# A change to a kernel

A Trainium2 kernel in raw Bass. Each change is traced through the code before it is run; then its result is given, and at the end why.

## The inputs

From the reference program:

~~~python
D_MODEL = 1024
BATCH = 1
SEQ = 128
DEPTH = 2
DEC_BATCH = 1
DEC_SEQ = 256
PAST_LEN = 128
GRID_W = 64
N_RG = (DEPTH + 1) // 2
N_GLA = DEPTH // 2
N_ADA = 6
EPS = 1e-6
D_RNN = D_MODEL
CONV_W = 4
CONV_LEFT = 2
RG_BLOCKS = 16
RG_BW = D_RNN // RG_BLOCKS
RG_C = 8.0
GLA_HEADS = 4
GLA_DK = D_MODEL // 2 // GLA_HEADS
GLA_DV = D_MODEL // GLA_HEADS
GLA_QK = GLA_HEADS * GLA_DK
GLA_V = GLA_HEADS * GLA_DV
GLA_RANK = 16
GLA_TAU = 16.0
GLA_CHUNK = 64
GLA_IN = 2 * GLA_QK + 2 * GLA_V + 2 * GLA_RANK
PEER_HEADS = 8
PEER_NKEYS = 128
PEER_N = PEER_NKEYS * PEER_NKEYS
PEER_DKEY = 256
PEER_HALF = PEER_DKEY // 2
PEER_TOPK = 16
PEER_BLOCK = 128
kernel_name = 'hybrid_rglru_gla_peer_diffusion_step'
~~~

The reference program's inputs, by name, type and shape:

~~~text
x_prompt: float32 [1, 128, 1024]
x_sample: float32 [1, 256, 1024]
state_rglru: float32 [1, 1, 2, 1024]
state_gla: float32 [1, 1, 2, 4, 128, 256]
c: float32 [1, 1024]
c_ctx: float32 [1024]
norm1_g: float32 [2, 1024]
norm2_g: float32 [2, 1024]
ada_w: float32 [2, 1024, 6144]
ada_b: float32 [2, 6144]
peer_wq: float32 [2, 1024, 2048]
peer_k1: float32 [2, 8, 128, 128]
peer_k2: float32 [2, 8, 128, 128]
peer_u: float32 [2, 16384, 1024]
peer_v: float32 [2, 16384, 1024]
rg_w_in: float32 [1, 1024, 2048]
rg_conv_w: float32 [1, 4, 1024]
rg_conv_b: float32 [1, 1024]
rg_wa: float32 [1, 2, 16, 64, 64]
rg_ba: float32 [1, 2, 1024]
rg_wi: float32 [1, 2, 16, 64, 64]
rg_bi: float32 [1, 2, 1024]
rg_lambda: float32 [1, 2, 1024]
rg_w_out: float32 [1, 1024, 1024]
gla_w_in: float32 [1, 1024, 3104]
gla_w_alpha: float32 [1, 2, 16, 512]
gla_b_alpha: float32 [1, 2, 512]
gla_norm_g: float32 [1, 1024]
gla_w_out: float32 [1, 1024, 1024]
final_norm_g: float32 [1024]
~~~

## The kernel

This version passes the check below. Parts that the changes do not touch are left out, as marked.

~~~python
from contextlib import ExitStack
import concourse.bass as bass
from concourse import mybir
P = 128
D = 1024
C = D // P
TP, TS = 128, 256
T = TP + TS
NT = T // P
DEPTH = 2
NMOD = 6
GRID_W = 64
ROWS = TS // GRID_W
EPS_COL = 0
SLABS = 4
SW = 256
PAD_L, PAD_R = 2, 1
WX = T + PAD_L + PAD_R
WPAD = WX + PAD_L + PAD_R
S0 = TP + PAD_L + PAD_R
HEADS, DK, DV = 4, 128, 256
CH = 64
NCH = T // CH
RANK = 16
TAU = 16.0
PH, NK, TOPK = 8, 128, 16
NEXP = NK * NK
NB = NT * PH
US, VS, DS = 8, 12, 8
RG_C = 8.0
GELU_C = 0.7978845608028654
AW = 3120
NEG = -3.0e38
F32 = mybir.dt.float32
U32 = mybir.dt.uint32
ALU = mybir.AluOpType
ACT = mybir.ActivationFunctionType
AX_X = mybir.AxisListType.X
V_COND, V_N1, V_N2, V_ADAB = 0, 16, 32, 48
V_CW, V_CB, V_BA, V_BI, V_LAM, V_H0, V_BAL, V_GNG, V_FG, V_EPS, V_END = (
    144, 176, 184, 200, 216, 232, 248, 256, 264, 272, 273)
SEQ = [("ada", j) for j in range(8)]
# ... lines 43 to 49 left out
PLACE = {item: k for k, item in enumerate(SEQ)}
_more = PLACE["rg_out", 0]
SLOT = [k % (SLABS + 2) if k < _more else 2 + (k - _more) % SLABS for k in range(len(SEQ))]
TURN = [SLOT[:k].count(SLOT[k]) for k in range(len(SEQ))]
BEFORE = [max([i for i in range(k) if SLOT[i] == SLOT[k]], default=None) for k in range(len(SEQ))]
BLOCKS = []
for _l in range(DEPTH):
    BLOCKS += [(_l, _h, _t) for _h in range(PH) for _t in (1, 2)] + [(_l, _h, 0) for _h in range(PH)]
NBLK = len(BLOCKS)
class Stream:
    def __init__(self, tag, w, a, n, rot, rot_end):
# ... lines 61 to 81 left out
        count, last = {"A": 0, "V": 0}, {}
        for k, (name, i, eng, incs) in enumerate(uses + end):
            banks = rot if k < len(uses) else rot_end
            b = banks[(k if k < len(uses) else k - len(uses)) % len(banks)]
# ... lines 86 to 90 left out
            if k == len(uses) - 1:
                self.mixed = dict(count)
        self.stages = [("wal", 0), ("acc", 0)] + [("t", i) for i in range(self.ng)] + [("n", 0), ("n1", 0), ("n2", 0), ("z", 0)]
        self.stages += [("l", i) for i in range(self.ng)] + [("q", i) for i in range(self.ng)] + [("ls", 0)]
        self.stages += [("v", i) for i in heads] + [("cs", 0)] + [("g", i) for i in range(self.ng)] + [("e", 0), ("k3", 0)]
        self.stages += [("kt", i) for i in range(2 * self.nt)] + [("at", i) for i in range(self.nt)]
        for step in plan:
            h = int(step[1])
            self.stages += [("u", (h, i)) for i in range(2 * self.steps)] if step[0] == "u" else [(step[0], h)]
        self.stages += [("w", i) for i in range(self.ng)]
        self.stages += [("n", 1), ("n1", 1), ("n2", 1)] + [("x", i) for i in range(2 * self.nt)]
        self.final = [("acc", 1)] + [("T", i) for i in range(self.ng)] + [("n", 2), ("y", 0)]
STREAMS = [Stream("P", 0, 0, TP, (0, 1), (0, 1)), Stream("S", 1, TP, TS, (2, 3, 4, 5, 6, 7), (2, 3, 4, 5))]
PROMPT, SAMPLE = STREAMS
JOINT = 2
ON = {"PE": ("t", "n", "z", "l", "q", "v", "g", "kt", "at", "u", "o", "m", "w", "x", "T"),
      "ACT": ("wal", "acc", "t", "w", "T", "n", "n2", "l", "ls", "q", "e", "g", "kt", "o", "m", "x"),
      "DVE": ("wal", "t", "T", "w", "n1", "z", "cs", "v", "k3", "at", "u", "m", "y")}
SPECIAL = (16, 17, 18, 19, 20, 21, 22, 23, 24, 25, 40, 41)
AT = {
    "PE": (
        "QQQQQQQQQQQQSSSSSSSSSSSSSSSSSSSSSSSSSSSSSSSSSSSSSSSSSSSSSSSSSSSSSSSSSSSSSSSSSSSSSQQQQQQQQPPPPPPPQPQP"
        "PPPPPPPPPPQPPQPPPPPPPPPPPPPPPQPPQPPPPPQPQPPQQQQQQQQQQSSSSQSQQQQQPPP",
        [0, 0, 26, 27, 58, 59, 90, 91, 122, 123, 154, 155, 256, 256, 256, 256, 260, 267, 268, 268, 268, 268, 268,
         268, 268, 268, 268, 268, 268, 268, 268, 268, 268, 268, 277, 277, 277, 277, 277, 277, 277, 277, 277, 277,
         277, 287, 289, 289, 289, 289, 289, 289, 289, 289, 289, 289, 289, 289, 289, 289, 289, 289, 289, 289, 289,
         289, 289, 289, 289, 289, 289, 290, 294, 294, 294, 294, 297, 304, 304, 304, 304, 308, 309, 311, 312, 314,
         315, 324, 325, 384, 384, 389, 394, 397, 397, 398, 401, 401, 401, 404, 404, 406, 406, 410, 416, 422, 422,
         422, 422, 425, 436, 436, 436, 436, 438, 438, 439, 439, 446, 452, 452, 452, 453, 453, 454, 454, 454, 454,
         455, 468, 468, 468, 468, 468, 470, 471, 485, 491, 499, 499, 499, 504, 504, 532, 533, 535, 536, 539, 540,
         601, 602, 608, 608, 640, 640, 640, 640, 644, 644, 644, 660, 661, 676, 677, 768, 768, 768]),
    "ACT": (
        "SQQQQQQQQQQQQSSSSSSSSSSSSSSSSSSSSSSSSSSSSSSSSSSSSSSSSSSSPQQQQQQQPPPPPPPPQQPPPPPPPQQPPPPPQQPPPPQPQPPP"
        "PQQQQQQQQQQSSQSSSQSQQQQQPPPP",
        [1, 1, 37, 37, 73, 73, 109, 109, 145, 145, 181, 181, 217, 289, 289, 290, 299, 300, 302, 305, 307, 307,
         307, 307, 307, 312, 312, 312, 312, 312, 312, 312, 312, 312, 321, 321, 321, 321, 335, 335, 335, 335, 335,
         335, 335, 336, 340, 340, 340, 341, 345, 348, 352, 352, 352, 352, 352, 356, 357, 359, 361, 361, 373, 374,
         433, 433, 446, 447, 449, 451, 451, 458, 459, 461, 461, 461, 469, 478, 478, 484, 484, 499, 500, 502, 518,
         518, 520, 520, 535, 536, 536, 538, 539, 556, 569, 570, 571, 571, 572, 577, 577, 607, 608, 609, 611, 613,
         613, 685, 685, 685, 685, 721, 721, 733, 733, 734, 734, 734, 734, 751, 752, 769, 770, 787, 864, 864, 864,
         864]),
    "DVE": (
        "STTTTTTTTSSSSSSSSSSSSSSSSSSSSSSSSSSSSSSSSSSSSSSSSSSSSSSSPTTPPPPPPPPPPPPPPPPPPPPPPPPPPPPPPPPPPTTSSSSS"
        "PPP",
        [0, 40, 80, 120, 160, 200, 240, 280, 319, 329, 337, 339, 339, 339, 346, 359, 359, 359, 359, 359, 359,
         364, 377, 379, 379, 379, 379, 379, 379, 379, 379, 379, 379, 379, 379, 379, 379, 379, 379, 379, 379, 379,
         379, 379, 379, 379, 379, 379, 379, 379, 379, 384, 387, 390, 397, 399, 399, 399, 417, 488, 500, 500, 509,
         520, 521, 522, 524, 524, 540, 543, 560, 560, 561, 563, 565, 574, 580, 580, 580, 580, 580, 580, 580, 581,
         600, 600, 600, 603, 603, 620, 624, 640, 640, 760, 760, 809, 820, 820, 820, 821, 959, 959, 959]),
}
def pieces(engine, slots):
    todo = {s.tag: iter([(s.w, name, i) for name, i in s.stages + s.final if name in ON[engine]]) for s in STREAMS}
    todo["Q"] = iter([(w, name, h) for w in (JOINT, 1, 0) for h in range(2 if w == JOINT else 0, PH) for name in ("pq", "ps")])
    todo["T"] = iter([(None, "tops", g) for g in SPECIAL])
    table = [[] for _ in range(slots)]
    turns, at = AT[engine]
    for turn, slot in zip(turns, at, strict=True):
        table[slot].append(next(todo[turn]))
    return table
ACT_SLOTS, DVE_SLOTS = 18, 20
QUERY_AT = {JOINT: 0, 1: PH, 0: 2 * PH}
STAGES = {"PE": pieces("PE", NBLK * TOPK + 1), "ACT": pieces("ACT", ACT_SLOTS * NBLK + 1),
          "DVE": pieces("DVE", DVE_SLOTS * NBLK + 1)}
class Chain:
    def __init__(self, eng, sem):
        self.eng, self.sem, self.n = eng, sem, 0
    def mark(self, ins):
        self.n += 1
        ins.then_inc(self.sem, 1)
        return self.n
    def need(self, n):
        self.eng.wait_ge(self.sem, n)
    def __call__(self, ins):
        self.need(self.mark(ins))
def build(nc, x_t, pos_t, vecs, ident_d, mask_d, iota_d, keys_t, ada_w, peer_wq, peer_u, peer_v, rg_w_in,
          rg_wa, rg_wi, rg_w_out, gla_w_in, w_alpha, state_gla, gla_w_out, y_t, st_rg, st_gla):
    ctx = ExitStack()
    with ctx:
        def sb(name, shape, dt=F32):
            return ctx.enter_context(nc.sbuf_tensor(name, shape, dt))
        sems = {}
        def sem(name):
            if name not in sems:
                sems[name] = ctx.enter_context(nc.semaphore(name))
            return sems[name]
# ... lines 176 to 193 left out
        def part(at, size):
            return big[:, at:at + size]
        def chunks(a):
            return a.rearrange("p (c t) -> p c t", c=C)
# ... lines 198 to 210 left out
        ubuf = [part(i * D, D) for i in range(US)]
        vbuf = [part((US + i) * D, D) for i in range(VS)]
        glab = slab[4:6]
        B = [part(21504 + 2048 * i, 2048) for i in range(9)]
        Q = [B[2][:, 0:D], B[2][:, D:2 * D], B[6][:, 0:D], B[6][:, D:2 * D], B[7][:, 0:D], B[7][:, D:2 * D], B[8][:, 0:D],
# ... lines 216 to 225 left out
        def score_slots(a, nt):
            return [[a[:, (2 * s + half) * nt * NK:(2 * s + half + 1) * nt * NK].rearrange("p (t k) -> p t k", t=nt)
                     for half in range(2)] for s in range(2)]
# ... lines 229 to 265 left out
        rz = sb("rz", [P, 1])
        sc = [sb(f"sc{i}", [P, TOPK]) for i in range(12)]
        nmax = [sb(f"nmax{i}", [P, 1]) for i in range(12)]
        esum = [sb(f"esum{i}", [P, 1]) for i in range(12)]
        idx = [sb(f"idx{i}", [P, TOPK], U32) for i in range(12)]
        dots = [sb(f"dots{i}", [P, TOPK]) for i in range(2)]
        inner = [sb(f"inner{i}", [P, TOPK]) for i in range(2)]
        tanh = [sb(f"tanh{i}", [P, TOPK]) for i in range(2)]
        wts = [sb(f"wts{i}", [P, TOPK]) for i in range(3)]
        def kept(g):
            layer, h, t = BLOCKS[g]
            return 4 + h if t == 0 else g % 4
        psum = ctx.enter_context(nc.psum_tensor("psum", [P, 8 * 512], F32))
# ... lines 279 to 282 left out
        u_in = [sem(f"u_in{i}") for i in range(US)]
        v_in = [sem(f"v_in{i}") for i in range(VS)]
        u_free, v_free = sem("u_free"), sem("v_free")
# ... lines 286 to 289 left out
        SEG = [(0, TP), (TP, T)]
        LOADS = []
# ... lines 292 to 301 left out
        GLAB = [(w, name, i, m) for w, name, i, m in LOADS if m is not None]
        GLAB_AT = {(w, m): k for k, (w, name, i, m) in enumerate(GLAB)}
# ... lines 304 to 306 left out
            def wait_used(k):
                name, j = SEQ[k]
                if name == "ada":
                    sp.wait_ge(sem("ada_used"), j + 1)
                else:
                    sp.wait_ge(sem(name + "_mm"), 2 * j + 2)
            sources = {"rg_in": rg_w_in[0], "rg_out": rg_w_out[0]}
            def stream(first, end):
                for k in range(first, end):
                    name, j = SEQ[k]
                    w = ada_w[j // 24] if name == "ada" else sources[name]
                    n = j % 24 if name == "ada" else (j + 4) % 8 if name == "rg_in" else j
                    if BEFORE[k] is not None:
                        wait_used(BEFORE[k])
                    sp.dma_start(slab[SLOT[k]][:, :, :],
                                 w.rearrange("(c p) n -> p c n", p=P)[:, :, n * SW:(n + 1) * SW]
                                 ).then_inc(slab_in[SLOT[k]], 16)
            def queries(w, h):
                src = peer_wq[0 if w == JOINT else 1].rearrange("(c p) n -> p c n", p=P)
                sp.dma_start(wq[w].rearrange("p (c n) -> p c n", c=C), src[:, :, h * SW:(h + 1) * SW]).then_inc(wq_in, 16)
            def mixer_slab(k):
                w, name, i, m = GLAB[k]
                src, n = (gla_w_out[0], m - 12) if m >= 12 else (gla_w_in[0, :, 0:3 * D], m)
                if k >= 2:
                    uw, uname, ui, um = GLAB[k - 2]
                    sp.wait_ge(sem(STREAMS[uw].tag + "mm"), STREAMS[uw].k[uname, ui] + 1)
                sp.dma_start(glab[k % 2], src.rearrange("(c p) n -> p c n", p=P)[:, :, n * SW:(n + 1) * SW]
                             ).then_inc(glab_in[k % 2], 16)
# ... lines 335 to 362 left out
            sp.wait_ge(sem("y_out"), 64)
            sp.wait_ge(sem("st_rg_out"), 16)
            for i in range(2):
                sp.wait_ge(sem(f"st_gla_out{i}"), 64)
        @block.gpsimd
        def _(pool):
            pool.memset(bd_flat, 0.0).then_inc(sem("bd_zero"), 1)
            pool.memset(ones[:, :], 1.0).then_inc(sem("ones_set"), 1)
            pool.memset(zrow[:, :], 0.0).then_inc(sem("ones_set"), 1)
            u_rows = peer_u.rearrange("l n d -> (l n) d")
            v_rows = peer_v.rearrange("l n d -> (l n) d")
            pool.wait_ge(sem("h_ready"), 32)
            for g, (layer, h, t) in enumerate(BLOCKS):
                if t == 0:
                    pool.wait_ge(sem("idx_p"), PH * layer + h + 1)
                else:
                    pool.wait_ge(sem("idx_s"), 2 * PH * layer + 2 * h + t)
                rows = idx[kept(g)]
                for j in range(TOPK):
                    n = g * TOPK + j
                    if n >= US:
                        pool.wait_ge(u_free, n - US + 1)
                    pool.indirect_dma_start(
                        ubuf[n % US], None, u_rows,
                        bass.IndirectOffsetOnAxis(ap=rows[:, j:j + 1], axis=0)).then_inc(u_in[n % US], 16)
                for j in range(TOPK):
                    n = g * TOPK + j
                    if n >= VS:
                        pool.wait_ge(v_free, n - VS + 1)
                    pool.indirect_dma_start(
                        vbuf[n % VS], None, v_rows,
                        bass.IndirectOffsetOnAxis(ap=rows[:, j:j + 1], axis=0)).then_inc(v_in[n % VS], 16)
        @block.scalar
        def _(act):
            link = Chain(act, sem("act_step"))
            act.dma_start(vec[:, :], vecs).then_inc(vec_in, 16)
            act.dma_start(xT[:, :, :], x_t).then_inc(x_in, 16)
            act.dma_start(chunks(pos_buf), pos_t).then_inc(pos_in, 16)
            act.wait_ge(vec_in, 16)
            act.activation(cond[:, :, :].rearrange("p c s -> p s c"),
                           vec[:, V_COND:V_COND + 16].rearrange("p (s c) -> p s c", s=2),
                           ACT.Silu).then_inc(sem("cond_ready"), 1)
            act.dma_start(ident[:, :], ident_d).then_inc(const_in, 16)
            act.dma_start(iota16[:, :], iota_d).then_inc(const_in, 16)
            act.dma_start(wz[:, :, :], gla_w_in[0].rearrange("(c p) n -> p c n", p=P)[:, :, 3 * D:3 * D + 2 * RANK]
                          ).then_inc(sem("wz_in"), 16)
            act.wait_ge(sem("bd_zero"), 1)
            for kind, w in enumerate((rg_wa, rg_wi)):
                for d in range(2):
                    for half in range(2):
                        act.dma_start(bd[64 * half:64 * half + 64, 2 * d + kind, :, 64 * half:64 * half + 64],
                                      w[0, d].rearrange("(c two) i j -> two i c j", two=2)[half]).then_inc(bd_in, 16)
            link(act.activation(lamv[:, 0, :], vec[:, V_LAM:V_LAM + 2 * C], ACT.Abs))
            act.activation(lamv[:, 1, :], lamv[:, 0, :], ACT.Exp, scale=-1.0).then_inc(sem("lam_exp"), 1)
            def rows(group):
                act.wait_ge(sem("ada_used"), 8 * (group + 1))
                if group:
                    act.wait_ge(sem("ada_cols"), group)
                act.activation(ada_rows, bank[5 + group % 3], ACT.Copy).then_inc(sem("ada_rows"), 1)
            def squares(n):
                for c in range(C):
                    act.wait_ge(sem("x_ev"), C * n + c + 1)
                    act.activation(sq[:, c, :], xT[:, c, :], ACT.Square).then_inc(sem("sq_ready"), 1)
            def deviation(n):
                act.wait_ge(sem("ss_ready"), n + 1)
                act.activation(sd[:, :], bank[4][:, 0:T], ACT.Sqrt, scale=1.0 / D,
                               bias=vec[:, V_EPS:V_EPS + 1]).then_inc(sem("sd_ready"), 1)
            def modulate(n):
                act.wait_ge(sem("gs_ready"), n + 1)
                for c in range(C):
                    if c % 2 == 0:
                        act.wait_ge(sem("xn_ready"), 4 * n + c // 2 + 1)
                    for s, (a, b) in enumerate(SEG):
                        act.activation((hP0 if n else hT)[:, c, a:b], xn[:, c, a:b], ACT.Identity,
                                       scale=gs_of[0][:, n, c, s:s + 1], bias=mods_of[0][:, 3 * n * C + c, s:s + 1]
                                       ).then_inc(sem("h_ready"), 1)
            def queries(w, h):
                width = T if w == JOINT else STREAMS[w].n
                if w == 0 and h == 0:
                    act.wait_ge(sem("st_gla_out0"), 64)
                for half in range(2):
                    act.wait_ge(sem("q_mm"), 2 * (QUERY_AT[w] + h) + half + 1)
                    act.activation(qT[w][half], bank[6 + half][:, 0:width], ACT.Copy).then_inc(sem("q_ev"), 1)
            def scores(w, h):
                nt = NT if w == JOINT else STREAMS[w].nt
                if h >= 2:
                    if w == JOINT:
                        act.wait_ge(sem("idx_s"), 2 * (h - 1))
                        act.wait_ge(sem("idx_p"), h - 1)
                    elif w == 1:
                        act.wait_ge(sem("idx_s"), 2 * PH + 2 * (h - 1))
                    else:
                        act.wait_ge(sem("idx_p"), PH + h - 1)
                for half in range(2):
                    act.wait_ge(sem("s_mm"), 2 * (QUERY_AT[w] + h) + half + 1)
# ... lines 458 to 460 left out
            def mixer(w, name, i):
# ... lines 462 to 465 left out
                def square(dst, first, at):
                    for j in range(s.G):
                        c = first * s.G + j
                        act.wait_ge(ed, at + j + 1)
                        act.activation(dst[:, c, :], xT[:, c, s.a:s.a + n], ACT.Square).then_inc(sem(s.tag + "sq"), 1)
# ... lines 471 to 477 left out
                elif name == "acc":
                    g_end = {(1, 0): 16, (0, 0): 24, (1, 1): 40, (0, 1): 48}[w, i]
                    act.wait_ge(v_free, g_end * TOPK)
                    for k, b in enumerate(acc_banks[w]):
                        act.activation(s.xacc[i][:, k * 512:(k + 1) * 512], bank[b], ACT.Copy
# ... lines 483 to 514 left out
                elif name == "q":
                    act.wait_ge(mm, s.k["q", i] + 1)
                    act.activation(s.qk[:, i * 512:(i + 1) * 512], out, ACT.Copy,
                                   scale=DK ** -0.5 if i < s.ng // 2 else 1.0).then_inc(ea, 1)
                elif name == "e":
                    act.wait_ge(sem(s.tag + "bc"), 2)
                    act.activation(s.la, s.bc, ACT.Exp, scale=1.0 / TAU).then_inc(sem(s.tag + "e"), 1)
                    act.activation(s.kin, s.bc, ACT.Exp, scale=-1.0 / TAU).then_inc(sem(s.tag + "e"), 1)
                    act.wait_ge(sem(s.tag + "dd"), 2)
                    act.activation(s.labs, s.labs, ACT.Exp, scale=1.0 / TAU).then_inc(sem(s.tag + "e"), 1)
                    for d in range(2):
                        last = CH - 1 if d == 0 else 0
                        half = HEADS * n
                        act.activation(s.gdec[:, d * HEADS * s.nch:(d + 1) * HEADS * s.nch],
                                       s.bc[:, d * half:(d + 1) * half].rearrange("p (n i) -> p n i", i=CH)[:, :, last],
                                       ACT.Exp, scale=1.0 / TAU).then_inc(sem(s.tag + "e"), 1)
                elif name == "g":
                    act.wait_ge(mm, s.k["g", i] + 1)
# ... lines 533 to 551 left out
                elif name == "m":
                    act.wait_ge(mm, s.k["m", i] + 1)
                    if i >= 1:
                        act.wait_ge(sem(s.tag + "or"), i)
                    act.activation(s.sd, out[:, 0:n], ACT.Sqrt, scale=1.0 / DV, bias=vec[:, V_EPS:V_EPS + 1]
                                   ).then_inc(ea, 1)
                elif name == "x":
                    act.wait_ge(mm, s.k["x", i] + 1)
                    act.activation(s.xtok[1][:, i * 512:(i + 1) * 512], out, ACT.Copy).then_inc(ea, 1)
            def stages(slot):
                for w, name, i in STAGES["ACT"][slot]:
                    if name == "pq":
                        queries(w, i)
                    elif name == "ps":
                        scores(w, i)
                    else:
                        mixer(w, name, i)
            def rows_of(g):
                r, slot = kept(g), ACT_SLOTS * g
                layer, h, t = BLOCKS[g]
                if t == 0:
                    act.wait_ge(sem("idx_p"), PH * layer + h + 1)
                else:
                    act.wait_ge(sem("idx_s"), 2 * PH * layer + 2 * h + t)
                act.activation(sc[r][:, :], sc[r][:, :], ACT.Exp, bias=nmax[r][:, 0:1], accum_out=esum[r][:, 0:1]
                               ).then_inc(sem("exp_ready"), 1)
                stages(slot + 1)
                act.wait_ge(sem("inner_ready"), g + 1)
                act.activation(tanh[g % 2][:, :], inner[g % 2][:, :], ACT.Tanh, scale=GELU_C
                               ).then_inc(sem("tanh_ready"), 1)
                stages(slot + 2)
                act.wait_ge(sem("w_ready"), g + 1)
                for j in range(TOPK):
                    n = g * TOPK + j
                    if n >= DS:
                        act.wait_ge(v_free, n - DS + 1)
                    act.activation(diag[n % DS][:, :], ident[:, :], ACT.Copy, scale=wts[g % 3][:, j:j + 1]
                                   ).then_inc(sem("diag_ready"), 1)
                    stages(slot + 3 + j)
            squares(0)
            deviation(0)
            rows(0)
            modulate(0)
            act.wait_ge(sem("xpad_zero"), 1)
            for n in range(C):
                act.wait_ge(sem("rg_in_mm"), n + 1)
                act.activation(xpad[:, n, PAD_L:PAD_L + TP], bank[n % 4][:, 0:TP], ACT.Copy)
                act.activation(xpad[:, n, S0 + PAD_L:S0 + PAD_L + TS], bank[n % 4][:, TP:T], ACT.Copy
                               ).then_inc(sem("rg_in_ev"), 1)
            rows(1)
            for d in range(2):
                if d == 1:
                    rows(2)
                for kind, dst, col in ((0, g_a[d], V_BA), (1, g_i[d], V_BI)):
                    for c in range(C):
# ... lines 607 to 613 left out
            for d in range(2):
                if d == 1:
                    act.wait_ge(sem("xr_ready"), C)
                for c in range(C):
                    act.activation(g_b[d][:, c, :], g_a[d][:, c, :], ACT.Tanh, scale=dec4[:, d * C + c:d * C + c + 1]
                                   ).then_inc(sem("rg_tanh"), 1)
                act.wait_ge(sem("rg_tanh"), C * (d + 1))
# ... lines 621 to 645 left out
        def _(pe):
            def wait_slab(k):
                pe.wait_ge(slab_in[SLOT[k]], 16 * (TURN[k] + 1))
# ... lines 649 to 670 left out
            def ada_columns(group):
                pe.wait_ge(sem("ada_rows"), group + 1)
                if group == 0:
                    pe.wait_ge(const_in, 32)
                    pe.wait_ge(sem("sd_ready"), 1)
                else:
                    pe.wait_ge(sem("ada_mod"), group)
                for i in range(4):
                    mm = pe.transpose(bank[4][:, i * P:(i + 1) * P], ada_rows[:, i * P:(i + 1) * P], ident[:, :])
                mm.then_inc(sem("ada_cols"), 1)
            def square_sum(n, c):
                pe.wait_ge(sem("sq_ready"), C * n + c + 1)
                if n == 1 and c == 0:
                    pe.wait_ge(sem("ada_mod"), 6)
                mm = pe.matmul(bank[4][:, 0:T], ones[:, :], sq[:, c, :], start=(c == 0), stop=(c == C - 1))
                if c == C - 1:
                    mm.then_inc(sem("ss_ready"), 1)
            def project(name, n, out, rhs, signal, ready=None, chunks=range(C)):
                k = PLACE[name, n // 2]
                if n % 2 == 0 and chunks[0] == 0:
                    wait_slab(k)
                for c in chunks:
                    if ready is not None:
                        pe.wait_ge(ready[0], ready[1][c])
                    mm = pe.matmul(out, slab[SLOT[k]][:, c, (n % 2) * P:(n % 2 + 1) * P], rhs[:, c, :],
                                   start=(c == 0), stop=(c == C - 1))
                if chunks[-1] == C - 1:
                    mm.then_inc(signal, 1)
# ... lines 699 to 717 left out
            def scores(w, h):
                k = QUERY_AT[w] + h
                pe.wait_ge(keys_in, 16 if w == JOINT else 32)
                table = pkeys[0 if w == JOINT else 1]
                for half in range(2):
                    pe.wait_ge(sem("q_ev"), 2 * k + half + 1)
                    o = (2 * h + half) * NK
                    for t in range(NT if w == JOINT else STREAMS[w].nt):
                        mm = pe.matmul(bank[6 + half][:, t * P:(t + 1) * P], qT[w][half][:, t * P:(t + 1) * P],
                                       table[:, o:o + NK], start=True, stop=True)
                    mm.then_inc(sem("s_mm"), 1)
            def zero_acc(w):
                for b in acc_banks[w]:
                    pe.matmul(bank[b], zrow[0:1, :], zrow[0:1, 0:1].to_broadcast([1, 512]), start=True, stop=True,
                              skip_group_check=True)
            def mixer(w, name, i):
# ... lines 734 to 740 left out
                def slab_of(m):
                    k = GLAB_AT[s.w, m]
                    pe.wait_ge(glab_in[k % 2], 16 * (k // 2 + 1))
                    return glab[k % 2]
                def project(base, rhs):
                    for j in range(G):
                        if j % 2 == 0:
                            weights = slab_of(base + i * G // 2 + j // 2)
                        for c in range(C):
                            mm = pe.matmul(out[:, j * n:(j + 1) * n], weights[:, c, j % 2 * P:(j % 2 + 1) * P],
                                           rhs[:, c, :], start=(c == 0), stop=(c == C - 1), skip_group_check=True)
                    return mm
                if name in ("t", "T"):
                    layer = name == "T"
                    pe.wait_ge(sem(s.tag + "acc"), len(acc_banks[s.w]) * (2 if layer else 1))
                    for j in range(G):
                        c = i * G + j
# ... lines 758 to 845 left out
                mm.then_inc(mm_sem, 1)
            def stages(slot):
                for w, name, i in STAGES["PE"][slot]:
                    if name == "pq":
                        queries(w, i)
                    elif name == "ps":
                        scores(w, i)
                    else:
                        mixer(w, name, i)
            def rows_of(g):
                t = BLOCKS[g][2]
                for j in range(TOPK):
                    n = g * TOPK + j
                    pe.wait_ge(v_in[n % VS], 16 * (n // VS + 1))
                    pe.wait_ge(sem("diag_ready"), n + 1)
                    for half in range(2):
                        mm = pe.matmul(acc[t][:, half * 512:(half + 1) * 512], diag[n % DS][:, :],
                                       vbuf[n % VS][:, half * 512:(half + 1) * 512], start=False, stop=True,
                                       skip_group_check=True)
                    mm.then_inc(v_free, 1)
                    stages(n + 1)
            pe.wait_ge(sem("ones_set"), 2)
# ... lines 868 to 947 left out
        def _(dve):
# ... lines 949 to 989 left out
            def norm(n):
                dve.wait_ge(sem("sd_ready"), n + 1)
                link(dve.reciprocal(rstd[:, :], sd[:, :]))
                for c in range(0, C, 2):
                    dve.tensor_tensor(xn[:, c:c + 2, :], xT[:, c:c + 2, :],
                                      rstd[:, :].unsqueeze(1).to_broadcast([P, 2, T]), ALU.mult
                                      ).then_inc(sem("xn_ready"), 1)
            def top16(two):
# ... lines 998 to 1009 left out
                return last
            def row_tops(g):
                layer, h, t = BLOCKS[g]
                w = JOINT if layer == 0 else 1 if t else 0
                dve.wait_ge(sem("s_ev"), 2 * (QUERY_AT[w] + h + 1))
                table = scores_at[w][h % 2]
                k = t - 1 if w == 1 else t
                link.need(top16([(table[half][:, k, :], work[:, half * NK:(half + 1) * NK], v12[:, half, :],
                                  i12u[:, half, :]) for half in range(2)]))
            def choose(g):
                layer, h, t = BLOCKS[g]
                r = kept(g)
                made = link.mark(dve.tensor_tensor(cand[:, :].rearrange("p (a b) -> p a b", a=TOPK),
                                                   v12[:, 0, :].unsqueeze(2).to_broadcast([P, TOPK, TOPK]),
                                                   v12[:, 1, :].unsqueeze(1).to_broadcast([P, TOPK, TOPK]), ALU.add))
                link.mark(dve.tensor_scalar(i12[:, 0, :], i12u[:, 0, :], float(NK * layer), None, ALU.add))
                link.mark(dve.tensor_copy(i12[:, 1, :], i12u[:, 1, :]))
                link.need(made)
                if t == 0 and layer == 1:
                    dve.wait_ge(sem("w_ready"), 24)
                elif t and g >= 4:
                    last = g - 4 if g < 16 or g >= 28 else 12 + g % 4
                    dve.wait_ge(v_free, (last + 1) * TOPK)
                link.need(top16([(cand[:, :], cand2, sc[r], posu)]))
                link.mark(dve.tensor_scalar(abu[:, 0, :], posu[:, :], 4, None, ALU.logical_shift_right))
                link(dve.tensor_scalar(abu[:, 1, :], posu[:, :], 15, None, ALU.bitwise_and))
                cast = link.mark(dve.tensor_copy(ab[:, :, :], abu[:, :, :]))
                dve.tensor_scalar(nmax[r][:, :], sc[r][:, 0:1], -1.0, None, ALU.mult)
                link.need(cast)
                oh = onehot[:, :].rearrange("p (h j a) -> p h j a", h=2, j=TOPK)
                link(dve.tensor_tensor(oh, ab[:, :, :].unsqueeze(3).to_broadcast([P, 2, TOPK, TOPK]),
                                       iota16[:, :].unsqueeze(1).unsqueeze(1).to_broadcast([P, 2, TOPK, TOPK]),
                                       ALU.is_equal))
                link(dve.tensor_tensor(oh, oh, i12[:, :, :].unsqueeze(2).to_broadcast([P, 2, TOPK, TOPK]), ALU.mult))
                link(dve.tensor_reduce(e12[:, :, :], oh, AX_X, ALU.add))
                if t == 0 and layer == 1:
                    dve.wait_ge(v_free, 24 * TOPK)
                link(dve.scalar_tensor_tensor(idx[r][:, :], e12[:, 0, :], float(NK), e12[:, 1, :], ALU.mult, ALU.add))
                dve.memset(flag[:, :], 0.0).then_inc(sem("idx_s" if t else "idx_p"), 1)
            def mixer(w, name, i):
                s = STREAMS[w]
# ... lines 1051 to 1053 left out
                halves = [slice(0, half), slice(half, 2 * half)]
                def residual(first, layer, row, permuted=False):
                    for j in range(s.G):
                        c = first * s.G + j
                        x, y = xT[:, c, s.a:s.a + n], out[:, j * n:(j + 1) * n]
                        if permuted:
                            x = x.rearrange("p (r w) -> p r w", r=ROWS)
                            y = y.rearrange("p (w r) -> p r w", r=ROWS)
                        dve.scalar_tensor_tensor(x, y, mods_of[layer][:, row * C + c, w:w + 1], x, ALU.mult, ALU.add
                                                 ).then_inc(ed, 1)
# ... lines 1064 to 1135 left out
                elif name == "u":
# ... lines 1137 to 1151 left out
                    else:
# ... lines 1153 to 1158 left out
                        o = d * HEADS * s.nch + h * s.nch + chunk
                        dve.scalar_tensor_tensor(st[:, d, step, :], prev, s.gdec[:, o:o + 1], u, ALU.mult, ALU.add
                                                 ).then_inc(ed, 1)
                elif name == "m":
# ... lines 1163 to 1174 left out
                    ins.then_inc(sem(s.tag + "og"), 1)
            def stages(slot):
                for w, name, i in STAGES["DVE"][slot]:
                    if name == "tops":
                        row_tops(i)
                        choose(i)
                    else:
                        mixer(w, name, i)
            def rows_of(g):
                layer, h, t = BLOCKS[g]
                slot = DVE_SLOTS * g
                x = (PROMPT if t == 0 else SAMPLE).xtok[layer]
                if t == 2:
                    x = x[:, D:2 * D]
                elif t == 1:
                    x = x[:, 0:D]
                dot, inn, r = dots[g % 2], inner[g % 2], kept(g)
                for j in range(TOPK):
                    n = g * TOPK + j
                    dve.wait_ge(u_in[n % US], 16 * (n // US + 1))
                    dve.scalar_tensor_tensor(ubuf[n % US], ubuf[n % US], 1.0, x, ALU.mult, ALU.mult,
                                             accum_out=dot[:, j:j + 1]).then_inc(u_free, 1)
                    stages(slot + 1 + j)
                ahead = g + 2
                look = ahead < NBLK and ahead not in SPECIAL
                dve.wait_ge(u_free, (g + 1) * TOPK)
                link(dve.tensor_tensor(inn[:, :], dot[:, :], dot[:, :], ALU.mult))
                link(dve.tensor_scalar(inn[:, :], inn[:, :], 0.044715, 1.0, ALU.mult, ALU.add))
                dve.tensor_tensor(inn[:, :], inn[:, :], dot[:, :], ALU.mult).then_inc(sem("inner_ready"), 1)
                stages(slot + 17)
                if look:
                    row_tops(ahead)
                stages(slot + 18)
                dve.wait_ge(sem("exp_ready"), g + 1)
                link(dve.reciprocal(rz[:, :], esum[r][:, :]))
                link(dve.tensor_scalar(sc[r][:, :], sc[r][:, :], rz[:, 0:1], 0.5, ALU.mult, ALU.mult))
                link(dve.tensor_tensor(sc[r][:, :], sc[r][:, :], dot[:, :], ALU.mult))
                dve.wait_ge(sem("tanh_ready"), g + 1)
                if g >= 3:
                    dve.wait_ge(sem("diag_ready"), (g - 2) * TOPK)
                dve.scalar_tensor_tensor(wts[g % 3][:, :], tanh[g % 2][:, :], 1.0, sc[r][:, :], ALU.add, ALU.mult
                                         ).then_inc(sem("w_ready"), 1)
                stages(slot + 19)
                if look:
                    choose(ahead)
                stages(slot + 20)
            def peers():
                for g in range(2):
                    row_tops(g)
                    choose(g)
                dve.wait_ge(sem("xt_ev"), 6)
                stages(0)
                for g in range(NBLK):
                    rows_of(g)
            norm(0)
            modulation(0)
            dve.memset(part(6144, C * WPAD), 0.0).then_inc(sem("xpad_zero"), 1)
            for c in range(C):
                dve.wait_ge(sem("rg_in_ev"), c + 1)
                cw = [vec[:, V_CW + c * 4 + j:V_CW + c * 4 + j + 1] for j in range(4)]
                link(dve.tensor_scalar(xr[:, c, :], xpad[:, c, 0:WX], cw[0], vec[:, V_CB + c:V_CB + c + 1], ALU.mult,
                                       ALU.add))
                for j in range(1, 4):
                    ins = dve.scalar_tensor_tensor(xr[:, c, :], xpad[:, c, j:j + WX], cw[j], xr[:, c, :], ALU.mult,
                                                   ALU.add)
                    if j < 3:
                        link(ins)
# ... lines 1242 to 1244 left out
            for d in range(2):
# ... lines 1246 to 1248 left out
                dve.wait_ge(sem("rg_a"), C * (d + 1))
                link(dve.scalar_tensor_tensor(g_b[d], g_a[d], 1.0, g_b[d], ALU.add, ALU.mult))
                link(dve.tensor_tensor(g_b[d], g_b[d], g_i[d], ALU.mult))
                for c in range(C):
                    for s_, (a, b) in enumerate(((0, TP), (S0, WX))):
                        w_ = slice(a, b) if d == 0 else (slice(b - 1, a - 1, -1) if a else slice(b - 1, None, -1))
                        h0 = vec[:, V_H0 + d * C + c:V_H0 + d * C + c + 1] if s_ else 0.0
                        dve.tensor_tensor_scan(g_i[d][:, c, w_], g_a[d][:, c, w_], g_b[d][:, c, w_], h0, ALU.mult,
                                               ALU.add).then_inc(sem("rg_scan"), 1)
                if d == 0:
                    modulation(3)
# ... lines 1260 to 1283 left out
def kernel(**inputs):
# ... lines 1285 to 1289 left out
    def feat(v):
        v = v.reshape(-1, C, P)
        return v.transpose(2, 0, 1).reshape(P, -1)
# ... lines 1293 to 1299 left out
    def to_feat(x):
        return np.ascontiguousarray(x.T.reshape(C, P, -1).transpose(1, 0, 2))
# ... lines 1302 to 1321 left out
    mask = np.concatenate([np.tile(j <= i, (1, HEADS)), np.tile(j >= i, (1, HEADS))], axis=1).astype(np.uint32)
    arrays = {
        "x_t": to_feat(x), "pos_t": to_feat(pos), "vecs": vecs, "ident": np.eye(P, dtype=f), "mask": mask,
        "iota": np.tile(np.arange(TOPK, dtype=f), (P, 1)), "keys_t": keys,
# ... lines 1326 to 1332 left out
    ins = [nc.dram_tensor("in_" + k, v.shape, mb.dt.from_np(v.dtype), kind="ExternalInput").ap() for k, v in arrays.items()]
    outs = [nc.dram_tensor("out_" + k, s, mb.dt.float32, kind="ExternalOutput").ap() for k, s in (
# ... lines 1335 to 1343 left out
~~~

## The check

Each version is built for the chip and then run in the instruction-level simulator with its race detector on. The run must end, and the outputs must be finite and agree with the reference within bounds. A version can fail by a data race, a semaphore race, a deadlock, NaN or inf, wrong values, a read of memory that it has not written, or a refusal by the build. The simulator fills memory that was never written with NaN and refuses most reads of bytes that still belong to an earlier tile.

## Change 1, to the kernel above

~~~diff
--- before.py
+++ after.py
@@ -26,7 +26,7 @@
 PH, NK, TOPK = 8, 128, 16
 NEXP = NK * NK
 NB = NT * PH
-US, VS, DS = 8, 12, 8
+US, VS, DS = 10, 10, 8
 RG_C = 8.0
 GELU_C = 0.7978845608028654
 AW = 3120
@@ -109,34 +109,34 @@
 SPECIAL = (16, 17, 18, 19, 20, 21, 22, 23, 24, 25, 40, 41)
 AT = {
     "PE": (
-        "QQQQQQQQQQQQSSSSSSSSSSSSSSSSSSSSSSSSSSSSSSSSSSSSSSSSSSSSSSSSSSSSSSSSSSSSSSSSSSSSSQQQQQQQQPPPPPPPQPQP"
-        "PPPPPPPPPPQPPQPPPPPPPPPPPPPPPQPPQPPPPPQPQPPQQQQQQQQQQSSSSQSQQQQQPPP",
-        [0, 0, 26, 27, 58, 59, 90, 91, 122, 123, 154, 155, 256, 256, 256, 256, 260, 267, 268, 268, 268, 268, 268,
-         268, 268, 268, 268, 268, 268, 268, 268, 268, 268, 268, 277, 277, 277, 277, 277, 277, 277, 277, 277, 277,
-         277, 287, 289, 289, 289, 289, 289, 289, 289, 289, 289, 289, 289, 289, 289, 289, 289, 289, 289, 289, 289,
-         289, 289, 289, 289, 289, 289, 290, 294, 294, 294, 294, 297, 304, 304, 304, 304, 308, 309, 311, 312, 314,
-         315, 324, 325, 384, 384, 389, 394, 397, 397, 398, 401, 401, 401, 404, 404, 406, 406, 410, 416, 422, 422,
-         422, 422, 425, 436, 436, 436, 436, 438, 438, 439, 439, 446, 452, 452, 452, 453, 453, 454, 454, 454, 454,
-         455, 468, 468, 468, 468, 468, 470, 471, 485, 491, 499, 499, 499, 504, 504, 532, 533, 535, 536, 539, 540,
-         601, 602, 608, 608, 640, 640, 640, 640, 644, 644, 644, 660, 661, 676, 677, 768, 768, 768]),
+        "QQQQQQQQQQQQSSSSSSSSSSSSSSSSSSSSSSSSSSSSSSSSSSSSSSSSSSSSSSSSSSSSSSSSSSSSSSSSSSSSSQQQQQQQQPPPPPPPQQPP"
+        "PPPPPQQPPPPPPPPPPPPPPPPPPPPPPPPPPPQQPPPPPQQQQQQQQQQQQSSSSQQSQQQQPPP",
+        [0, 0, 24, 25, 56, 57, 88, 89, 120, 121, 152, 153, 256, 256, 256, 256, 259, 266, 267, 267, 267, 267, 267,
+         267, 271, 271, 274, 275, 278, 278, 281, 281, 284, 284, 294, 294, 294, 294, 294, 294, 294, 294, 294, 294,
+         294, 297, 299, 299, 299, 299, 299, 299, 299, 299, 301, 301, 301, 301, 301, 301, 301, 301, 302, 302, 302,
+         302, 302, 302, 302, 302, 303, 304, 308, 308, 311, 311, 313, 321, 321, 321, 321, 329, 330, 336, 336, 343,
+         344, 350, 351, 384, 384, 394, 398, 399, 399, 400, 400, 401, 404, 412, 412, 418, 418, 426, 434, 434, 435,
+         435, 435, 435, 435, 437, 440, 440, 441, 441, 442, 442, 443, 454, 455, 455, 456, 457, 458, 458, 458, 458,
+         459, 460, 461, 461, 462, 463, 469, 470, 473, 482, 484, 489, 489, 500, 501, 533, 534, 539, 540, 544, 545,
+         605, 606, 609, 610, 640, 640, 640, 640, 644, 645, 649, 661, 662, 677, 678, 768, 768, 768]),
     "ACT": (
-        "SQQQQQQQQQQQQSSSSSSSSSSSSSSSSSSSSSSSSSSSSSSSSSSSSSSSSSSSPQQQQQQQPPPPPPPPQQPPPPPPPQQPPPPPQQPPPPQPQPPP"
-        "PQQQQQQQQQQSSQSSSQSQQQQQPPPP",
-        [1, 1, 37, 37, 73, 73, 109, 109, 145, 145, 181, 181, 217, 289, 289, 290, 299, 300, 302, 305, 307, 307,
-         307, 307, 307, 312, 312, 312, 312, 312, 312, 312, 312, 312, 321, 321, 321, 321, 335, 335, 335, 335, 335,
-         335, 335, 336, 340, 340, 340, 341, 345, 348, 352, 352, 352, 352, 352, 356, 357, 359, 361, 361, 373, 374,
-         433, 433, 446, 447, 449, 451, 451, 458, 459, 461, 461, 461, 469, 478, 478, 484, 484, 499, 500, 502, 518,
-         518, 520, 520, 535, 536, 536, 538, 539, 556, 569, 570, 571, 571, 572, 577, 577, 607, 608, 609, 611, 613,
-         613, 685, 685, 685, 685, 721, 721, 733, 733, 734, 734, 734, 734, 751, 752, 769, 770, 787, 864, 864, 864,
+        "SQQQQQQQQQQQQSSSSSSSSSSSSSSSSSSSSSSSSSSSSSSSSSSSSSSSSSSSPQQQQQQQPPPPPPPQPQPPPQPPQPPPPPPPPPPQQPPPPPPQ"
+        "QQQQQQQQQQQSQQSSSSSQQQQQPPPP",
+        [1, 1, 35, 37, 71, 73, 107, 109, 143, 145, 179, 181, 215, 289, 298, 298, 299, 300, 301, 304, 307, 307,
+         307, 307, 307, 311, 315, 315, 315, 327, 327, 330, 330, 330, 340, 340, 340, 340, 347, 347, 349, 349, 350,
+         350, 351, 352, 356, 356, 359, 359, 363, 366, 371, 371, 371, 371, 372, 379, 379, 380, 389, 395, 397, 398,
+         433, 451, 451, 451, 451, 451, 452, 460, 460, 460, 464, 464, 487, 498, 498, 498, 498, 499, 499, 505, 520,
+         521, 523, 523, 523, 524, 531, 535, 537, 541, 552, 554, 556, 559, 559, 571, 572, 608, 609, 610, 613, 613,
+         622, 685, 685, 686, 695, 721, 733, 734, 736, 736, 737, 737, 739, 752, 753, 770, 771, 788, 864, 864, 864,
          864]),
     "DVE": (
         "STTTTTTTTSSSSSSSSSSSSSSSSSSSSSSSSSSSSSSSSSSSSSSSSSSSSSSSPTTPPPPPPPPPPPPPPPPPPPPPPPPPPPPPPPPPPTTSSSSS"
         "PPP",
-        [0, 40, 80, 120, 160, 200, 240, 280, 319, 329, 337, 339, 339, 339, 346, 359, 359, 359, 359, 359, 359,
-         364, 377, 379, 379, 379, 379, 379, 379, 379, 379, 379, 379, 379, 379, 379, 379, 379, 379, 379, 379, 379,
-         379, 379, 379, 379, 379, 379, 379, 379, 379, 384, 387, 390, 397, 399, 399, 399, 417, 488, 500, 500, 509,
-         520, 521, 522, 524, 524, 540, 543, 560, 560, 561, 563, 565, 574, 580, 580, 580, 580, 580, 580, 580, 581,
-         600, 600, 600, 603, 603, 620, 624, 640, 640, 760, 760, 809, 820, 820, 820, 821, 959, 959, 959]),
+        [0, 40, 80, 120, 160, 200, 240, 280, 318, 341, 342, 342, 343, 346, 351, 370, 372, 375, 377, 377, 387,
+         393, 397, 397, 398, 398, 398, 398, 398, 403, 403, 404, 404, 405, 405, 405, 406, 406, 407, 407, 407, 407,
+         407, 408, 408, 408, 408, 408, 408, 408, 409, 413, 414, 417, 417, 422, 428, 433, 437, 507, 508, 511, 515,
+         543, 544, 545, 547, 547, 568, 569, 572, 572, 573, 573, 575, 577, 587, 588, 589, 590, 591, 591, 592, 593,
+         594, 595, 595, 597, 597, 610, 615, 627, 630, 767, 774, 828, 828, 828, 828, 831, 958, 958, 958]),
 }
 def pieces(engine, slots):
     todo = {s.tag: iter([(s.w, name, i) for name, i in s.stages + s.final if name in ON[engine]]) for s in STREAMS}
@@ -372,26 +372,33 @@
             u_rows = peer_u.rearrange("l n d -> (l n) d")
             v_rows = peer_v.rearrange("l n d -> (l n) d")
             pool.wait_ge(sem("h_ready"), 32)
-            for g, (layer, h, t) in enumerate(BLOCKS):
-                if t == 0:
-                    pool.wait_ge(sem("idx_p"), PH * layer + h + 1)
-                else:
-                    pool.wait_ge(sem("idx_s"), 2 * PH * layer + 2 * h + t)
-                rows = idx[kept(g)]
+            def first_table(g, j):
+                n = g * TOPK + j
+                if j == 0:
+                    layer, h, t = BLOCKS[g]
+                    if t == 0:
+                        pool.wait_ge(sem("idx_p"), PH * layer + h + 1)
+                    else:
+                        pool.wait_ge(sem("idx_s"), 2 * PH * layer + 2 * h + t)
+                if n >= US:
+                    pool.wait_ge(u_free, n - US + 1)
+                pool.indirect_dma_start(
+                    ubuf[n % US], None, u_rows,
+                    bass.IndirectOffsetOnAxis(ap=idx[kept(g)][:, j:j + 1], axis=0)).then_inc(u_in[n % US], 16)
+            def second_table(g, j):
+                n = g * TOPK + j
+                if n >= VS:
+                    pool.wait_ge(v_free, n - VS + 1)
+                pool.indirect_dma_start(
+                    vbuf[n % VS], None, v_rows,
+                    bass.IndirectOffsetOnAxis(ap=idx[kept(g)][:, j:j + 1], axis=0)).then_inc(v_in[n % VS], 16)
+            for j in range(TOPK):
+                first_table(0, j)
+            for g in range(NBLK):
                 for j in range(TOPK):
-                    n = g * TOPK + j
-                    if n >= US:
-                        pool.wait_ge(u_free, n - US + 1)
-                    pool.indirect_dma_start(
-                        ubuf[n % US], None, u_rows,
-                        bass.IndirectOffsetOnAxis(ap=rows[:, j:j + 1], axis=0)).then_inc(u_in[n % US], 16)
-                for j in range(TOPK):
-                    n = g * TOPK + j
-                    if n >= VS:
-                        pool.wait_ge(v_free, n - VS + 1)
-                    pool.indirect_dma_start(
-                        vbuf[n % VS], None, v_rows,
-                        bass.IndirectOffsetOnAxis(ap=rows[:, j:j + 1], axis=0)).then_inc(v_in[n % VS], 16)
+                    second_table(g, j)
+                    if g + 1 < NBLK:
+                        first_table(g + 1, j)
         @block.scalar
         def _(act):
             link = Chain(act, sem("act_step"))
@@ -577,7 +584,7 @@
                                ).then_inc(sem("exp_ready"), 1)
                 stages(slot + 1)
                 act.wait_ge(sem("inner_ready"), g + 1)
-                act.activation(tanh[g % 2][:, :], inner[g % 2][:, :], ACT.Tanh, scale=GELU_C
+                act.activation(tanh[g % 2][:, :], inner[g % 2][:, :], ACT.Tanh, scale=2 * GELU_C
                                ).then_inc(sem("tanh_ready"), 1)
                 stages(slot + 2)
                 act.wait_ge(sem("w_ready"), g + 1)
@@ -1192,28 +1199,27 @@
                 for j in range(TOPK):
                     n = g * TOPK + j
                     dve.wait_ge(u_in[n % US], 16 * (n // US + 1))
-                    dve.scalar_tensor_tensor(ubuf[n % US], ubuf[n % US], 1.0, x, ALU.mult, ALU.mult,
+                    dve.scalar_tensor_tensor(ubuf[n % US], ubuf[n % US], 0.5, x, ALU.mult, ALU.mult,
                                              accum_out=dot[:, j:j + 1]).then_inc(u_free, 1)
                     stages(slot + 1 + j)
                 ahead = g + 2
                 look = ahead < NBLK and ahead not in SPECIAL
                 dve.wait_ge(u_free, (g + 1) * TOPK)
                 link(dve.tensor_tensor(inn[:, :], dot[:, :], dot[:, :], ALU.mult))
-                link(dve.tensor_scalar(inn[:, :], inn[:, :], 0.044715, 1.0, ALU.mult, ALU.add))
+                link(dve.tensor_scalar(inn[:, :], inn[:, :], 4 * 0.044715, 1.0, ALU.mult, ALU.add))
                 dve.tensor_tensor(inn[:, :], inn[:, :], dot[:, :], ALU.mult).then_inc(sem("inner_ready"), 1)
-                stages(slot + 17)
-                if look:
-                    row_tops(ahead)
-                stages(slot + 18)
                 dve.wait_ge(sem("exp_ready"), g + 1)
                 link(dve.reciprocal(rz[:, :], esum[r][:, :]))
-                link(dve.tensor_scalar(sc[r][:, :], sc[r][:, :], rz[:, 0:1], 0.5, ALU.mult, ALU.mult))
-                link(dve.tensor_tensor(sc[r][:, :], sc[r][:, :], dot[:, :], ALU.mult))
+                link(dve.scalar_tensor_tensor(sc[r][:, :], sc[r][:, :], rz[:, 0:1], dot[:, :], ALU.mult, ALU.mult))
+                stages(slot + 17)
                 dve.wait_ge(sem("tanh_ready"), g + 1)
                 if g >= 3:
                     dve.wait_ge(sem("diag_ready"), (g - 2) * TOPK)
                 dve.scalar_tensor_tensor(wts[g % 3][:, :], tanh[g % 2][:, :], 1.0, sc[r][:, :], ALU.add, ALU.mult
                                          ).then_inc(sem("w_ready"), 1)
+                stages(slot + 18)
+                if look:
+                    row_tops(ahead)
                 stages(slot + 19)
                 if look:
                     choose(ahead)
~~~

### Trace

**Step 1. The hunks in order.**
- `US, VS, DS = 10, 10, 8`: the `ubuf`/`vbuf` split of `big` and the counts of `u_in`/`v_in`.
- `AT`: new slots for the pieces on PE, ACT and DVE, with new strings for PE and ACT.
- gpsimd: gathers interleave `second_table(g, j)` with `first_table(g + 1, j)`.
- ACT: tanh scale becomes `2 * GELU_C`.
- DVE `rows_of`: 0.5 in the dot, `4 * 0.044715`, one fused operation on `sc[r]`, earlier `exp_ready` and `tanh_ready` waits, and `row_tops(ahead)` after `w_ready`.

**Step 2. Ring space.** `ubuf` is `part(i * D, D)`, so it now covers 0..10239. `vbuf` starts at `(US + i) * D` and covers 10240..20479. The total stays at 20 rows and 20 semaphores, and `B` starts at 21504. Does an early buffer still own 8192..10239 when `ubuf[8]` and `ubuf[9]` are filled? They were `vbuf[0]` and `vbuf[1]`, reached only after `u_free` 8; now they need only `h_ready` 32 and `idx_s` 1. `xpad` covers 6144..9263. Its DVE readers precede the peers on that queue and feed the values behind `h_ready`. Both calls of `modulate` give 16 counts each, so 32 means they have completed. Other early aliases lie in left-out lines and cannot be settled.

**Step 3. Ring counts.** Gather n=10 waits `u_free` 1 and writes slot 0; its consumer waits `16 * (10 // 10 + 1)` = 32. At n=767 the slot is 7, the wait is `u_free` 758 and the consumer waits 16*77. `v` has the same arithmetic. One gather at a time is open per semaphore, because reuse waits on its consumer, so a shared DMA count cannot be met early.

**Step 4. Does the new gather order block?** `u(0,0..15)` needs at most `u_free` 6. Then `v(0,0)`, `u(1,0)` with `idx_s` 2 and `u_free` 7, and so on. `v(0,10)` waits `v_free` 1, which needs diag 0, `w_ready` 1 and all `u(0,*)`, issued earlier. Middle: `u(g+1,0)` waits on the index of g+1, chosen inside `rows_of(g-1)`; that needs `u` rows through g-1 and `v_free` through block g-3 by `choose`'s own wait, and through the tanh wait eight rows of block g-2, all issued. At g=47 no `first_table` follows.

Special blocks: counting back from the end of the DVE string, tops 24 and 25 sit at 433 and 437, inside g=21, and 40 and 41 at 767 and 774, inside g=38. All precede their gathers.

Index lifetime: `choose(g)` waits `v_free` for block g-4 (12..15 for 24..27; `24 * TOPK` for prompt blocks of layer 1). Both gathers of the old user have then finished reading `idx`.

**Step 5. Arithmetic.** With d = dot/2, `inn` becomes d(1 + 4·0.044715·d²), and the scale `2 * GELU_C` restores GELU_C·dot(1 + 0.044715·dot²). `wts` becomes (tanh+1)·softmax·d, equal to the former 0.5 factor times dot. The values agree.

**Step 6. The fused operation.** `scalar_tensor_tensor(sc, sc, rz[:, 0:1], dot, mult, mult)` has two SBUF tensors and one [P,1] scalar, all starting at partition 0, so it is legal for DVE. The Trainium skill warns in the VectorE page that DRAIN does not protect a same-engine read of a fresh statistic. Here `link(dve.reciprocal(...))` waits before `rz` is read, `u_free` at `(g + 1) * TOPK` covers `dot`, and `exp_ready` covers `sc` and `esum`. The fused operation is linked before `wts` reads `sc`. `inner` is not rewritten before g+2, after tanh of g was awaited. `wts[g % 3]` keeps the wait `(g - 2) * TOPK`. No ordering edge is lost.

**Step 7. Can the earlier `exp_ready` wait close a cycle?** ACT issues Exp of g after its slots through 18g. DVE now waits after slots through 20g+16. An ACT piece at or below 18g must not need a DVE piece at 20g+17 or later. Joint scores: h=2 is at ACT 35, g=1 j=14, waiting for `idx_p` 1 from the top at DVE 40, the end of g=1. DVE gets there after `w_ready` 2, already seen by ACT, and `choose(3)` has no ring wait. No cycle arises.

Bank reuse: PE `pq` h=3 at slot 24 may need h=2 copied by ACT 35. That slot follows diag 30, needing `v_free` 23, while PE has signalled 24. PE `ps` at 25 needs ACT 37, past diag 31 needing 24; PE has 25. The last joint pair, PE 152/153, against ACT 179 (diag 158, needs 151) and 181 (diag 159, needs 152) also runs.

**Step 8. Layer 1 queries.** Tops 24 at DVE 433 need scores at ACT 379, after Exp 21; PE 329/330 precedes, and ACT needs `v_free` 328. Scores (1,6) at ACT 571, g=31, wait `idx_s` 26, block 33, chosen after `w_ready` of 31. Scores (1,7) at 608 wait for block 35, chosen in g=33.

Prompt h=2 scores at ACT 685 come after Exp 38 and before tanh 38, and wait `idx_p` 9. Top 40 is at DVE 767, after j=6 of g=38, before the new exp wait. Scores h=3 at 686 need top 41 at 774, j=13, also before it. PE 605 waits on ACT 685, which needs diag 607 and so `v_free` 600; PE has 605.

Scores h=4 at 733 (diag 650, needs 643) serve PE 644; 752 (diag 667, needs 660) serves PE 661; 770 (diag 683, needs 676) serves PE 677. The counts suffice, some by one.

**Step 9. Mixer pieces.** DVE 318 is g=15, slot+18, now after `w_ready`, so ACT can reach `acc` at 289, after Exp 16. ACT 298 (g=16, j=7) can wait for DVE 341, the first slot of g=17: by then `w_ready` of 16 is out and `u(17,0)` is issued after `v(16,0)`. Final sample pieces: ACT 736, g=40 j=13, may wait for DVE 828, g=41 j=7, before the exp wait of 41; `v(40,7)` needs `v_free` 638 and PE stands at 649. DVE `y` at 831 may need ACT 739, after Exp 41, which does not need DVE beyond that row. The inner waits of `mixer` are left out, so the remaining slots cannot each be traced.

**Step 10. Weighing.** The arithmetic balances, ring counts are consistent, and every traced cross-engine wait has a producer earlier on its queue. Residual risk is an unseen mixer wait under the new table, or an unseen alias at 8192..10239. The riskiest new access is the earlier fill of `ubuf[8]`, closed for `xpad` by `pool.wait_ge(sem("h_ready"), 32)` together with the index wait. The forecast is a pass.

Verdict before the run: it passes the check (chance of passing: 85 in 100).

### Result

The version deadlocked.

~~~text
DeadlockException: Deadlock detected!
simulate(): machine quiescent with 32 timeline(s) still parked — deadlock:
  core 0 I-12015: parked on SemWait { wait: SyncWait { sync_type: semaphore, id: 196, ant_name: Some("Ssq"), wait_mode: sem_ge_imm, wait_value: Some(13), wait_reg: None }, receive_overhead_ns: 29 }
  core 0 I-17317: parked on SemWait { wait: SyncWait { sync_type: semaphore, id: 185, ant_name: Some("exp_ready"), wait_mode: sem_ge_imm, wait_value: Some(21), wait_reg: None }, receive_overhead_ns: 7 }
  core 0 I-224: parked on SemWait { wait: SyncWait { sync_type: semaphore, id: 143, ant_name: Some("q_mm"), wait_mode: sem_ge_imm, wait_value: Some(18), wait_reg: None }, receive_overhead_ns: 0 }
  core 0 I-2955: parked on SemWait { wait: SyncWait { sync_type: semaphore, id: 127, ant_name: Some("v_free"), wait_mode: sem_ge_imm, wait_value: Some(314), wait_reg: None }, receive_overhead_ns: 8 }
[cut]
~~~

## Trying a fix

DVE, in `rows_of(20)`, awaits `exp_ready` 21. PE awaits `Ssq` 13, likely in the sample stream's second `n` at slot 313; `v_free` is then 313, so the pool lacks 314. SP likely awaits `q_mm` 18. The ACT line is cut. Counting back through the stage lists, `w` 2 and 3 sit at ACT 359, in g=19, and DVE 417, which is slot+17 of g=20. ACT's square, likely the thirteenth, needs that residual before Exp 20. The change put the `exp_ready` wait ahead of `stages(slot + 17)`: a cycle. Step 7 gives the rule but never applies it here. The repair can run slot+17 after `inner_ready` but before the Exp wait. Reordering there covers every such slot; retiming 417 would cover one pair.

~~~diff
--- before.py
+++ after.py
@@ -1209,8 +1209,8 @@
                 link(dve.tensor_scalar(inn[:, :], inn[:, :], 4 * 0.044715, 1.0, ALU.mult, ALU.add))
                 dve.tensor_tensor(inn[:, :], inn[:, :], dot[:, :], ALU.mult).then_inc(sem("inner_ready"), 1)
+                stages(slot + 17)
                 dve.wait_ge(sem("exp_ready"), g + 1)
                 link(dve.reciprocal(rz[:, :], esum[r][:, :]))
                 link(dve.scalar_tensor_tensor(sc[r][:, :], sc[r][:, :], rz[:, 0:1], dot[:, :], ALU.mult, ALU.mult))
-                stages(slot + 17)
                 dve.wait_ge(sem("tanh_ready"), g + 1)
                 if g >= 3:
~~~

DVE can now serve slot 417 before it needs Exp 20. The last `u` gather of g=20 follows `v` gather 319, which needs `v_free` 310, and PE has 313, so the dots complete. Slot+17 loses a precondition and still precedes `w_ready`, so no wait is added to it. The fused operation stays linked before `wts`. Counts and space are unchanged. A second fault behind left-out mixer waits, or an alias in the rings, remains possible but less likely. Chance of passing: 89 in 100.

The patched version passed the check.

The pass confirms that serving slot+17 before the `exp_ready` wait frees the run; the patched version was not run on a chip. It does not confirm the try's readings of left-out lines, which are the SP wait, the PE stage and the calls of `square` and `residual`. The patch cures the fault. It gives up only the early place of the reciprocal and the fused operation. Moving the two DVE entries 417 earlier in `AT` is another place, untested.

## Why change 1 failed

An in-order queue reaches a piece only after every wait in front of it, so a wait placed before a scheduled slot must not depend on a piece in that slot or a later one. The printed code supplies the rule: ACT and DVE each run their `AT` table in queue order. In the passing kernel slots 17 and 18 both stood before that wait. A chip would hang too: the Trainium skill's page on debugging hangs lists unsatisfiable semaphore waits as a cause.

The trace in hindsight. Step 7 stated the right test, "An ACT piece at or below 18g must not need a DVE piece at 20g+17 or later", then applied it only to queries and scores and ended "No cycle arises". Step 9 turned to the mixer but left the remaining slots to the left-out inner waits. It also lists DVE 318 among the mixer pieces, but by the printed string that entry is a `T`, the tops of block 23, and it has no part in reaching `acc`.

With g=20 the limits are 360 and 417. Both tables are printed, and 417 is the moved slot itself. Counting the strings against `ON` names the entries at `359, 359` and `417, 417` as `w`. The printed `square` and `residual` show the semaphore between them.

Step 10's claim that every traced wait has a producer earlier on its queue covered only the chosen pairs. The ring counts and the arithmetic of the halved dot hold on recount.

To carry over. When a wait moves ahead of a scheduled slot, list every table entry in that slot, name the piece, and check that the instruction awaited does not sit behind a consumer of that piece, either on the other engine's queue or through the waits of a third engine.
